# A change to a kernel

A Trainium2 kernel in raw Bass. Each change is traced through the code before it is run; then its result is given, and at the end why.

## The inputs

From the reference program:

~~~python
D_MODEL = 1024
BATCH = 1
SEQ = 2048
DEPTH = 1
DEC_BATCH = 8
DEC_SEQ = 4
PAST_LEN = 8192
PAGE_SIZE = 128
HEAD_DIM = 64
MIX_WIDTH = D_MODEL
N_HEADS_SB = (MIX_WIDTH // HEAD_DIM) // 2
N_HEADS_DIL = MIX_WIDTH // HEAD_DIM - N_HEADS_SB
W_SB = N_HEADS_SB * HEAD_DIM
W_DIL = N_HEADS_DIL * HEAD_DIM
DILATIONS = ((128, 1), (512, 4), (2048, 16))
W_MAX = max(w for w, _ in DILATIONS)
ROT_DIM = HEAD_DIM // 4
ROPE_THETA = 500000.0
Q_BLOCK = 128
PLE_DIM = 256
SB_BIAS_INIT = -8.0
EPS = 1e-6
kernel_name = "hymba_stickbreak_dilated_decoder_step"
_drawn_inputs = setup_inputs
def setup_inputs(seed: int = 0) -> dict:
    key = jax.random.key(seed)
    ks = jax.random.split(key, 24)
    f32 = jnp.float32
    n_pages = PAST_LEN // PAGE_SIZE
    n_used = DEC_BATCH * n_pages
    n_phys = n_used + max(1, n_used // 4)
    n_buf = min(W_MAX, PAST_LEN)
    nrm = lambda k, shp, sc=1.0: jax.random.normal(k, shp, f32) * sc
    page_table = jax.random.permutation(ks[0], n_phys)[:n_used].reshape(DEC_BATCH, n_pages).astype(jnp.int32)
    return {
        "x_prompt": nrm(ks[1], (BATCH, SEQ, D_MODEL)),
        "x_sample": nrm(ks[2], (DEC_BATCH, DEC_SEQ, D_MODEL)),
        "cache_k_sb": nrm(ks[3], (DEPTH, n_phys, PAGE_SIZE, N_HEADS_SB, HEAD_DIM)),
        "cache_v_sb": nrm(ks[4], (DEPTH, n_phys, PAGE_SIZE, N_HEADS_SB, HEAD_DIM)),
        "cache_k_win": nrm(ks[5], (DEPTH, DEC_BATCH, n_buf, N_HEADS_DIL, HEAD_DIM)),
        "cache_v_win": nrm(ks[6], (DEPTH, DEC_BATCH, n_buf, N_HEADS_DIL, HEAD_DIM)),
        "page_table": page_table,
        "p_prompt": nrm(ks[7], (DEPTH, BATCH, SEQ, PLE_DIM)),
        "p_sample": nrm(ks[8], (DEPTH, DEC_BATCH, DEC_SEQ, PLE_DIM)),
        "attn_norm": 1.0 + nrm(ks[9], (DEPTH, D_MODEL), 0.02),
        "w_in": nrm(ks[10], (DEPTH, D_MODEL, 4 * MIX_WIDTH), D_MODEL ** -0.5),
        "sb_bias": SB_BIAS_INIT + nrm(ks[18], (DEPTH, N_HEADS_SB), 0.1),
        "q_norm_dil": 1.0 + nrm(ks[11], (DEPTH, HEAD_DIM), 0.02),
        "k_norm_dil": 1.0 + nrm(ks[12], (DEPTH, HEAD_DIM), 0.02),
        "out_norm_sb": 1.0 + nrm(ks[13], (DEPTH, W_SB), 0.02),
        "out_norm_dil": 1.0 + nrm(ks[14], (DEPTH, W_DIL), 0.02),
        "w_out": nrm(ks[15], (DEPTH, MIX_WIDTH, D_MODEL), MIX_WIDTH ** -0.5),
        "w_ple": nrm(ks[16], (DEPTH, PLE_DIM, D_MODEL), PLE_DIM ** -0.5),
        "w_ple_gate": nrm(ks[17], (DEPTH, D_MODEL, D_MODEL), D_MODEL ** -0.5),
    }
def setup_inputs(seed=0):
    import zlib
    import numpy as np
    out = dict(_drawn_inputs(seed))
    spreads = {}
    factors = {'attn_norm': 2.82,
     'q_norm_dil': 8.0,
     'k_norm_dil': 3.121,
     'out_norm_sb': 8.0,
     'out_norm_dil': 8.0}
    for name, (base, spread) in spreads.items():
        noise = np.random.default_rng([zlib.crc32(name.encode()), seed]).standard_normal(out[name].shape)
        drawn = base * np.exp(spread * noise) if base else spread * noise
        out[name] = __import__('jax').numpy.asarray(drawn.astype(out[name].dtype))
    for name, factor in factors.items():
        out[name] = (out[name] * factor).astype(out[name].dtype)
    return out
~~~

## The kernel

This version passes the check below. Parts that the changes do not touch are left out, as marked.

~~~python
import math
import concourse.bass as bass
from concourse import mybir
from contextlib import ExitStack
F32 = mybir.dt.float32
F32R = mybir.dt.float32r
I32 = mybir.dt.int32
ALU = mybir.AluOpType
ACT = mybir.ActivationFunctionType
AX = mybir.AxisListType
P = 128
D = 1024
# ... lines 13 to 23 left out
KC = D // P
# ... lines 25 to 40 left out
    def sem(self, name):
        self.used.append(self.nc.alloc_semaphore(name=f"{self.tag}_{name}"))
        return self.used[-1]
# ... lines 44 to 54 left out
def hold(eng, sem, value):
    eng.wait_ge(sem, value)
    if not isinstance(value, int):
        eng.sem_inc(TICK[0], 1)
TICK = [None]
def steps(eng, body):
    for item in (0, 1, 2):
        body(item, item % 2, item // 2)
    with eng.Fori(1, TILES // 2 - 1) as o:
# ... lines 64 to 73 left out
def load_prompt_quarter(sp, t, held, p, Q, loaded):
    qk_in = held[:, :].rearrange("p (a n d) -> p a n d", a=2, d=P)
    tiles = slice(Q * TILES // 4, (Q + 1) * TILES // 4)
    for i, src in enumerate((t["q_sb"], flat(t["k_sb_p"]))):
        rows = src.rearrange("(n p) c -> p n c", p=P)
        sp.dma_start(qk_in[:, i, tiles, :], rows[:, tiles, p * P:(p + 1) * P]).then_inc(loaded[Q], 16)
def project(nc, t, half, held, ahead_loaded, pair_loaded):
# ... lines 81 to 86 left out
    with ctx:
        m = Mem(nc, ctx, f"proj{half}")
        w_hi = m.sb("w_hi", [P, KC, GROUPS * W], F32R)
        w_lo = m.sb("w_lo", [P, KC, GROUPS * W], F32R)
        xT_hi = m.sb("xT_hi", [P, 2, KC, P], F32R)
        xT_lo = m.sb("xT_lo", [P, 2, KC, P], F32R)
        out = m.sb("out", [P, 2, GROUPS * W])
        g_attn = m.sb("g_attn", [P, KC])
# ... lines 95 to 109 left out
        w_hi_done = m.sem("w_hi_done")
        w_split = m.sem("w_split")
# ... lines 112 to 134 left out
        stage = out[:, :, :].rearrange("p a (b d) -> p (a b) d", d=D)
# ... lines 136 to 153 left out
        def room(c):
            return next_rows[:, c, :] if c < AHEAD else stage[:, c % 4, :]
        def loaded(eng, c):
            if c < AHEAD:
                eng.wait_ge(ahead_loaded[c], 16)
            else:
                eng.wait_ge(w_loaded[c % 4], 16 * ((c - AHEAD) // 4 + 1))
        def kept(item, slot):
            n = rows_of(item)
            by_chunk = "p (c r) -> p c r"
            hi, lo, scale = t["xT_hi"][bass.ts(item, P), :], t["xT_lo"][bass.ts(item, P), :], t["x_scale"][bass.ts(item, P), :]
            return ((xT_hi[:, slot, :, 0:n].bitcast(F32), hi.rearrange(by_chunk, r=P)[:, :, 0:n]),
                    (xT_lo[:, slot, :, 0:n].bitcast(F32), lo.rearrange(by_chunk, r=P)[:, :, 0:n]),
# ... lines 167 to 169 left out
        def _(sp):
# ... lines 171 to 181 left out
            for c in range(AHEAD, 2 * KC):
                if c >= AHEAD + 4:
                    hold(sp, w_split, c - 3)
# ... lines 185 to 271 left out
        def _(dve):
            dve.wait_ge(norm_loaded, 16)
            def split(c):
                k, cols = c // 2, slice((c % 2) * D, (c % 2 + 1) * D)
                dve.wait_ge(w_hi_done, c + 1)
                nc.vector.scalar_tensor_tensor(out=w_lo[:, k, cols], in0=room(c), scalar=g_attn[:, k:k + 1],
                                               in1=w_hi[:, k, cols].bitcast(F32), op0=ALU.mult,
                                               op1=ALU.subtract).then_inc(w_split, 1)
            def low_parts(item, slot, use):
# ... lines 281 to 283 left out
                for b in range(2):
                    dve.wait_ge(hi_done, 2 * item + b + 1)
                    src = ps_T[:, b, :].rearrange("p (c r) -> p c r", r=P)[:, :, 0:n]
                    nc.vector.tensor_tensor(xT_lo[:, slot, 4 * b:4 * b + 4, 0:n], src,
                                            xT_hi[:, slot, 4 * b:4 * b + 4, 0:n].bitcast(F32),
                                            ALU.subtract).then_inc(lo_done, 1)
            def norm_rotate(item, slot, use):
# ... lines 291 to 312 left out
                nc.vector.tensor_tensor(x1, rt[0:n, 0], rt[0:n, 1], ALU.subtract).then_inc(qk_step, 1)
# ... lines 314 to 319 left out
            split(0)
            split(1)
            if not mixer_b:
                low_parts(0, 0, 0)
            for c in range(2, 2 * KC):
                split(c)
# ... lines 326 to 331 left out
        def _(act):
            load_exp_ln_table(nc, act)
            act.wait_ge(norm_loaded, 16)
            def high_w(c):
                k, cols = c // 2, slice((c % 2) * D, (c % 2 + 1) * D)
                loaded(act, c)
                nc.scalar.activation(w_hi[:, k, cols], room(c), ACT.Copy, scale=g_attn[:, k:k + 1]) \
                    .then_inc(w_hi_done, 1)
            def high_parts(item, slot, use):
# ... lines 341 to 346 left out
                for b in range(2):
                    act.wait_ge(x_turned, 2 * item + b + 1)
                    src = ps_T[:, b, :].rearrange("p (c r) -> p c r", r=P)[:, :, 0:n]
                    nc.scalar.activation(xT_hi[:, slot, 4 * b:4 * b + 4, 0:n], src, ACT.Copy).then_inc(hi_done, 1)
# ... lines 351 to 376 left out
            for c in range(2, 2 * KC):
# ... lines 378 to 380 left out
        def _(pe):
# ... lines 382 to 392 left out
            def body(item, slot, use):
# ... lines 394 to 398 left out
                if first(item):
                    for k in range(KC):
                        pe.wait_ge(w_split, 2 * k + 2)
                        for g in range(GROUPS):
# ... lines 403 to 407 left out
                            mm = nc.tensor.matmul(ps_G[0:n, g, :], xT_lo[:, slot, k, 0:n], w_hi[:, k, cols],
                                                  start=False, stop=(k == KC - 1))
                            if k == KC - 1:
# ... lines 411 to 414 left out
                for g in range(GROUPS):
                    if not first(item):
                        pe.wait_ge(evacuated, GROUPS * item - GROUPS + g + 1)
                    for k in range(KC):
# ... lines 419 to 423 left out
                        mm = nc.tensor.matmul(ps_G[0:n, g, :], xT_lo[:, slot, k, 0:n], w_hi[:, k, cols],
                                              start=False, stop=(k == KC - 1))
# ... lines 426 to 432 left out
def stick_breaking_prompt(nc, t, held, pair_loaded, dil_qk_loaded):
# ... lines 434 to 454 left out
    def scaled_to(g):
        return g + 1 - NQ * (g // NP) - sum(x[2] == 0 for x in STEPS[:g % NP + 1])
    def totals_to(g):
        return g + 1 - NQ * (g // NP) - sum(x[1] == 0 for x in STEPS[:g % NP + 1])
# ... lines 459 to 482 left out
    with ctx:
# ... lines 484 to 502 left out
        sp_ = m.sb("sp", [P, 3, 2, 512])
# ... lines 504 to 540 left out
        def wait_free(eng, g):
            if g < ZS:
                if g > 0:
                    eng.wait_ge(turn_lo, g)
                return
            eng.wait_ge(a_done, g - ZS + 1)
# ... lines 547 to 589 left out
        def _(dve):
# ... lines 591 to 599 left out
            nc.vector.tensor_tensor(bias_lo[:, :], bias[:, :], bias_hi[:, :].bitcast(F32), ALU.subtract).then_inc(set_up, 1)
# ... lines 601 to 608 left out
            def first_fill(n):
                dve.wait_ge(turn_hi, n + 1)
                cols = slice(n * 512, (n + 1) * 512)
                nc.vector.tensor_tensor(T_lo[:, 0, :, cols], Z[:, n + 1, :, :], T_hi[:, 0, :, cols].bitcast(F32),
                                        ALU.subtract).then_inc(turn_lo, 1)
            def fill(g):
# ... lines 615 to 617 left out
                nc.vector.tensor_tensor(T_lo[:, p % 2, :, cols], Z[:, z(g), :, fill_cols(g)],
                                        T_hi[:, p % 2, :, cols].bitcast(F32), ALU.subtract).then_inc(turn_lo, 1)
# ... lines 620 to 629 left out
            def low(g, h):
                c, b = first_col(g), g % 2
                dve.wait_ge(hi_done, 2 * g + h + 1)
                nc.vector.tensor_tensor(sp_lo[:, b, h, c:512], sp_[:, g % 3, h, c:512],
                                        sp_hi[:, b, h, c:512].bitcast(F32), ALU.subtract).then_inc(lo_done, 1)
# ... lines 635 to 832 left out
def load_dilated_qk(sp, t, buf, p, loaded):
    view = buf[:, :].rearrange("p (a n d) -> p a n d", a=2, d=P)
    for i, src in enumerate((t["q_dl"], flat(t["k_win_p"]))):
        sp.dma_start(view[:, i, :, :], src.rearrange("(n p) c -> p n c", p=P)[:, :, p * P:(p + 1) * P]).then_inc(loaded, 16)
# ... lines 837 to 846 left out
def load_paged_constants(sp, t, held, loaded):
# ... lines 848 to 851 left out
    for name, src in (("ident", "ident"), ("own", "own_head4"), ("pick", "pick4"), ("newer", "newer"), ("every", "every"),
                      ("spread", "spread"), ("fresh", "fresh")):
        sp.dma_start(v[name], t[src]).then_inc(loaded, 16)
# ... lines 855 to 858 left out
def dilated_prompt(nc, t, held, dil_qk_loaded, paged_loaded):
# ... lines 860 to 869 left out
    GROUPS = sum(CLOSES)
# ... lines 871 to 881 left out
    def group(g):
        return GROUPS * (g // NI) + sum(CLOSES[:g % NI])
    def opens(g):
        return g % NI == 0 or CLOSES[g % NI - 1]
    def fill_of(g):
        return sum(not c for c in CLOSES[:g % NI])
    def branch(g):
        return NB * (g // NI) + ITEMS[g % NI][0]
    def branch_end(b):
        return NI * (b // NB) + sum(x[0] <= b % NB for x in ITEMS)
# ... lines 892 to 895 left out
    def dmas_to(b):
        return sum(DILS[e % NB] for e in range(b % 2, b + 1, 2))
    def short(g):
        return ITEMS[g % NI][0] == 2
    def shorts(g):
        return sum(short(e) for e in range(g + 1))
    ctx = ExitStack()
    with ctx:
# ... lines 904 to 979 left out
        def _(pool):
            def finish_lse(b):
                pool.wait_ge(ln_done, b + 1)
                nc.gpsimd.tensor_tensor(lse[:, b % 2, :, :], lse[:, b % 2, :, :], keep[:, b % 2, 0, :, :],
                                        ALU.subtract).then_inc(lse_done, 1)
# ... lines 985 to 1030 left out
        def _(dve):
# ... lines 1032 to 1035 left out
            def low(p, f, src):
                dve.wait_ge(turn_hi, FILLS * p + f + 1)
                cols = slice((f % 4) * 512, (f % 4 + 1) * 512)
                nc.vector.tensor_tensor(T_lo[:, p % 2, f // 4, cols], src, T_hi[:, p % 2, f // 4, cols].bitcast(F32),
                                        ALU.subtract).then_inc(turn_lo, 1)
# ... lines 1041 to 1105 left out
        def _(act):
            load_exp_ln_table(nc, act)
            def high(p, f, src):
                act.wait_ge(turned, FILLS * p + f + 1)
                nc.scalar.activation(T_hi[:, p % 2, f // 4, (f % 4) * 512:(f % 4 + 1) * 512], src, ACT.Copy).then_inc(turn_hi, 1)
# ... lines 1111 to 1157 left out
        def _(pe):
# ... lines 1159 to 1172 left out
            def score(g):
# ... lines 1174 to 1183 left out
                hi, lo = (D_hi, D_lo) if br == 1 else (T_hi[:, u, :, :], T_lo[:, u, :, :])
# ... lines 1185 to 1189 left out
                for n, (x, pos, head) in enumerate(blocks(g)):
# ... lines 1191 to 1193 left out
                    for c, (qt, kt) in enumerate(((hi, hi), (lo, hi), (hi, lo))):
# ... lines 1195 to 1253 left out
def stick_breaking_sample(nc, t, held, paged_loaded):
# ... lines 1255 to 1266 left out
    with ctx:
# ... lines 1268 to 1288 left out
        sp_ = m.sb("sp", [P, CK])
# ... lines 1290 to 1368 left out
        def _(dve):
# ... lines 1370 to 1407 left out
            nc.vector.tensor_tensor(an[:, :, :], zn[:, :, :], Sn[:, :, ::-1], ALU.subtract).then_inc(n_step, 1)
# ... lines 1409 to 1444 left out
            def argument(n):
# ... lines 1446 to 1449 left out
                nc.vector.scalar_tensor_tensor(out=a[:, :], in0=Z[:, :], scalar=shift[:, 0:1], in1=S[:, ::-1],
                                               op0=ALU.add, op1=ALU.subtract).then_inc(arg_done, 1)
# ... lines 1452 to 1636 left out
def dilated_sample(nc, t):
# ... lines 1638 to 1644 left out
    with ctx:
# ... lines 1646 to 1700 left out
        def chunk(src, b, c):
            if c == 0:
                return src[b, WIN - 512:WIN, :].rearrange("(n p) c -> p n c", p=P)
            return src[b].rearrange("(p r) c -> p r c", r=16)[:, 0:DEC_S, :]
# ... lines 1705 to 1733 left out
        def keys_to_sbuf(eng, copy, which, st, c):
            for e in range(E):
                for n in range(NA):
                    tt = tile_of(st, c, e, n)
                    if tt % 2 == which:
                        eng.wait_ge(turned, tt + 1)
                        if st > 0:
                            eng.wait_ge(scored, 2 * (st - 1) + c + 1)
# ... lines 1742 to 1787 left out
        def _(act):
            load_exp_ln_table(nc, act)
            def plain(out, src):
                return nc.scalar.activation(out, src, ACT.Copy)
# ... lines 1792 to 1851 left out
                nc.tensor.transpose(ps_T[0:DEC_S, 2, 0:P], s[:, 1024:KEYS], ident[:, :]).then_inc(p_turned, 1)
            def weigh(st):
                for x in range(2):
                    pe.wait_ge(p_copied[x], st + 1)
                pe.wait_ge(v_new_loaded, 16 * (st + 1))
                if st > 0:
                    pe.wait_ge(o_masked, st)
                for e in range(E):
                    nc.tensor.matmul(O[e * C:(e + 1) * C, :], pT_new[:, e * C:(e + 1) * C], v_new[:, e, :], start=True,
                                     stop=False)
                for x in range(NT):
                    if x % NA == 0:
                        pe.wait_ge(v_loaded[x // NA], 16 * E * (st + 1))
                    for e in range(E):
                        mm = nc.tensor.matmul(O[e * C:(e + 1) * C, :], pT[:, x, e * C:(e + 1) * C],
                                              v_in[:, x // NA, e, x % NA, :], start=False, stop=(x == NT - 1))
                mm.then_inc(av_done, 1)
                pe.wait_ge(o_masked, st + 1)
                if st > 0:
                    pe.wait_ge(row_copied, st)
                nc.tensor.matmul(R[0:E * DEC_S, :], pick[:, :], o_own[:, :], start=True, stop=True).then_inc(picked, 1)
            for st in range(STEPS):
                for c in range(2):
                    turn_keys(st, c)
                    score(st, c)
                turn_weights(st)
                weigh(st)
def merge(nc, t):
    PC = PLE // P
    N = TILES + 1
    ctx = ExitStack()
    with ctx:
        m = Mem(nc, ctx, "merge")
        wo_hi, wo_lo = (m.sb(f"wo_{x}", [P, KC, D], F32R) for x in ("hi", "lo"))
        wg_hi, wg_lo = (m.sb(f"wg_{x}", [P, KC, D], F32R) for x in ("hi", "lo"))
        wp_hi, wp_lo = (m.sb(f"wp_{x}", [P, PC, D], F32R) for x in ("hi", "lo"))
        yT_hi, yT_lo = (m.sb(f"yT_{x}", [P, KC, P], F32R) for x in ("hi", "lo"))
        xT_hi, xT_lo = (m.sb(f"xT_{x}", [P, KC, P], F32R) for x in ("hi", "lo"))
        pT_hi, pT_lo = (m.sb(f"pT_{x}", [P, PC, P], F32R) for x in ("hi", "lo"))
        x = m.sb("x", [P, 2, D])
        y = m.sb("y", [P, D])
        out = m.sb("out", [P, D])
        z = m.sb("z", [P, 2, D])
        o = m.sb("o", [P, 2, 4, W])
        lse = m.sb("lse", [P, 2, 3, H])
        top = m.sb("top", [P, H])
        share = m.sb("share", [P, 3, H])
        total = m.sb("total", [P, H])
        p_in = m.sb("p_in", [P, 2, PLE])
        junk = m.sb("junk", [P, W])
        stat = m.sb("stat", [P, 3, 2])
        mhalf = m.sb("mhalf", [P, 2])
        g_out = m.sb("g_out", [P, KC])
        ident = m.sb("ident", [P, P])
        T = m.ps("T", [P, 2, 512])
        Out = m.ps("Out", [P, 2, 512])
        Gate = m.ps("Gate", [P, 2, 512])
        Ple = m.ps("Ple", [P, 2, 512])
        consts = m.sem("consts")
        mhalf_set = m.sem("mhalf_set")
# ... lines 1912 to 1917 stand in the diff
        share_step = m.sem("share_step")
        share_exp = m.sem("share_exp")
        z_exp = m.sem("z_exp")
        silu_step = m.sem("silu_step")
        squared = m.sem("squared")
        mean_done = m.sem("mean_done")
        rms_done = m.sem("rms_done")
        y_done = m.sem("y_done")
        y_turned, y_hi, y_split = m.sem("y_turned"), m.sem("y_hi"), m.sem("y_split")
        x1_turned, x1_hi, x1_split = m.sem("x1_turned"), m.sem("x1_hi"), m.sem("x1_split")
        p_turned, p_hi, p_split = m.sem("p_turned"), m.sem("p_hi"), m.sem("p_split")
        out_done = m.sem("out_done")
        x1_done = m.sem("x1_done")
        gate_done = m.sem("gate_done")
        gate_exp = m.sem("gate_exp")
        gate_ln = m.sem("gate_ln")
        gate_sig = m.sem("gate_sig")
        ple_done = m.sem("ple_done")
        final_step = m.sem("final_step")
        stored = m.sem("stored")
        SH, FS = 10, 4
        def rows_of(i):
            return NS if i == 0 else P
        sets = [(t["w_out"][0], wo_hi, wo_lo, k) for k in range(KC)] \
            + [(t["w_ple_gate"][0], wg_hi, wg_lo, k) for k in range(KC)] \
            + [(t["w_ple"][0], wp_hi, wp_lo, k) for k in range(PC)]
        NW = len(sets)
        def piece(s, g):
            return o[:, s, 2 * g:2 * g + 2, :].rearrange("p b c -> p (b c)")
        rooms = [z[:, 1, :], piece(1, 0), piece(1, 1), out[:, :], x[:, 1, :], piece(0, 0), piece(0, 1), z[:, 0, :]]
        room_of = [0, 1, 2] + [3, 4, 5, 6, 7] * 3
# ... lines 1949 to 1957 stand in the diff
        @block.sync
        def _(sp):
            sp.dma_start(ident[:, :], t["ident"][:, :]).then_inc(consts, 16)
            with nc.allow_non_contiguous_dma(reason="the 1024 weights of the norms, once"):
                for i, n in enumerate(("out_norm_sb", "out_norm_dil")):
                    sp.dma_start(g_out[:, 4 * i:4 * i + 4], t[n][0].rearrange("(c p) -> p c", p=P)).then_inc(consts, 16)
            def load_in(i):
                n, s = rows_of(i), i % 2
                rows = slice((i - 1) * P, i * P)
                if i == 0:
                    srcs = [t["o_sb_s"]] + [t["o_dl_s"]] * 3
                    zs, ls = [t["z_sb_s"], t["z_dl_s"]], t["lse_one"].rearrange("n (b h) -> n b h", h=H)
                else:
                    srcs = [t["o_sb"][rows, :]] + [t["o_dil"][br][rows, :] for br in range(3)]
                    zs = [t["z_sb"][rows, :], t["z_dl"][rows, :]]
                    ls = t["lse_dil"][:, rows, :].rearrange("b n h -> n b h")
                sp.dma_start(lse[0:n, s], ls).then_inc(in_loaded[s], 16)
                for g, src in enumerate(zs):
                    sp.dma_start(z[0:n, s, g * W:(g + 1) * W], src).then_inc(in_loaded[s], 16)
                for g, src in enumerate(srcs):
                    sp.dma_start(o[0:n, s, g, :], src).then_inc(in_loaded[s], 16)
            def load_x(i):
                n = rows_of(i)
                sp.dma_start(x[0:n, i % 2, :], x_s if i == 0 else t["x_prompt"][0][(i - 1) * P:i * P, :]) \
                    .then_inc(x_loaded[i % 2], 16)
            def load_p(i):
                n = rows_of(i)
                sp.dma_start(p_in[0:n, i % 2, :], p_s if i == 0 else t["p_prompt"][0, 0][(i - 1) * P:i * P, :]) \
                    .then_inc(p_loaded[i % 2], 16)
            def load_w(c):
                src, hi, lo, k = sets[c]
                sp.dma_start(stage[c], src[k * P:(k + 1) * P, :]).then_inc(w_loaded[room_of[c]], 16)
            load_in(0)
            for c in range(5):
                load_w(c)
            load_x(0)
            load_p(0)
            load_p(1)
# ... lines 1996 to 2009 stand in the diff
            for i in range(1, N + 2):
                if i >= 2:
                    sp.wait_ge(final_step, FS * (i - 2) + FS)
                    dst = y_s if i == 2 else t["y_prompt"][0][(i - 3) * P:(i - 2) * P, :]
                    sp.dma_start(dst, out[0:rows_of(i - 2), :]).then_inc(stored, 16)
                if 2 <= i < N:
                    load_x(i)
                if i + 1 < N:
                    sp.wait_ge(p_turned, i)
                    load_p(i + 1)
                if i + 3 < N:
                    sp.wait_ge(y_done, 2 * (i + 1) + 2)
                    load_in(i + 3)
            sp.wait_ge(stored, 16 * N)
        @block.gpsimd
        def _(pool):
            nc.gpsimd.memset(mhalf[:, :], -0.5).then_inc(mhalf_set, 1)
# ... lines 2027 to 2032 stand in the diff
                nc.gpsimd.tensor_scalar(stat[0:n, 1, :], stat[0:n, 0, :], 1.0 / W, EPS, ALU.mult, ALU.add) \
                    .then_inc(mean_done, 1)
                pool.wait_ge(mean_done, i + 1)
                nc.gpsimd.tensor_tensor(stat[0:n, 2, :], stat[0:n, 1, :], mhalf[0:n, :], ALU.pow).then_inc(rms_done, 1)
        @block.vector
        def _(dve):
            def split(c):
                src, hi, lo, k = sets[c]
                dve.wait_ge(w_hi_done, c + 1)
                if c < KC:
                    nc.vector.scalar_tensor_tensor(out=lo[:, k, :], in0=stage[c], scalar=g_out[:, k:k + 1],
                                                   in1=hi[:, k, :].bitcast(F32), op0=ALU.mult, op1=ALU.subtract) \
                        .then_inc(w_split, 1)
                else:
                    nc.vector.tensor_tensor(lo[:, k, :], stage[c], hi[:, k, :].bitcast(F32), ALU.subtract) \
                        .then_inc(w_split, 1)
            def prepare(i):
                n, s, sl = rows_of(i), SH * i, i % 2
                dve.wait_ge(in_loaded[sl], 16 * 7 * (i // 2 + 1))
                nc.vector.tensor_tensor(top[0:n], lse[0:n, sl, 0], lse[0:n, sl, 1], ALU.max).then_inc(share_step, 1)
                dve.wait_ge(share_step, s + 1)
                nc.vector.tensor_tensor(top[0:n], top[0:n], lse[0:n, sl, 2], ALU.max).then_inc(share_step, 1)
                dve.wait_ge(share_step, s + 2)
                nc.vector.tensor_tensor(share[0:n], lse[0:n, sl], top[0:n].unsqueeze(1).to_broadcast([n, 3, H]), ALU.subtract) \
                    .then_inc(share_step, 1)
                dve.wait_ge(z_exp, 3 * i + 1)
                nc.vector.tensor_scalar(y[0:n, :], y[0:n, :], BIG, None, ALU.min).then_inc(silu_step, 1)
                dve.wait_ge(share_exp, i + 1)
                nc.vector.tensor_tensor(total[0:n], share[0:n, 0], share[0:n, 1], ALU.add).then_inc(share_step, 1)
                dve.wait_ge(share_step, s + 4)
                nc.vector.tensor_tensor(total[0:n], total[0:n], share[0:n, 2], ALU.add).then_inc(share_step, 1)
                dve.wait_ge(share_step, s + 5)
                nc.vector.reciprocal(total[0:n], total[0:n]).then_inc(share_step, 1)
                dve.wait_ge(share_step, s + 6)
                nc.vector.tensor_tensor(share[0:n], share[0:n], total[0:n].unsqueeze(1).to_broadcast([n, 3, H]), ALU.mult) \
                    .then_inc(share_step, 1)
                dve.wait_ge(share_step, s + 7)
                branches = o[0:n, sl, 1:4, :].rearrange("p b (h d) -> p (b h) d", d=DH)
                nc.vector.tensor_tensor(branches, branches,
                                        share[0:n].rearrange("p b h -> p (b h)").unsqueeze(2).to_broadcast([n, 3 * H, DH]),
                                        ALU.mult).then_inc(share_step, 1)
                dve.wait_ge(share_step, s + 8)
                nc.vector.tensor_tensor(o[0:n, sl, 1, :], o[0:n, sl, 1, :], o[0:n, sl, 2, :], ALU.add).then_inc(share_step, 1)
                dve.wait_ge(share_step, s + 9)
                nc.vector.tensor_tensor(o[0:n, sl, 1, :], o[0:n, sl, 1, :], o[0:n, sl, 3, :], ALU.add).then_inc(share_step, 1)
                dve.wait_ge(z_exp, 3 * i + 2)
                nc.vector.scalar_tensor_tensor(out=y[0:n, :], in0=z[0:n, sl, :], scalar=-1.0, in1=y[0:n, :],
                                               op0=ALU.mult, op1=ALU.max).then_inc(silu_step, 1)
                dve.wait_ge(z_exp, 3 * i + 3)
                nc.vector.tensor_tensor(y[0:n, :], y[0:n, :], z[0:n, sl, :], ALU.mult).then_inc(silu_step, 1)
                dve.wait_ge(rms_done, i + 1)
                dve.wait_ge(silu_step, 3 * i + 3)
                for g in range(2):
                    cols = slice(g * W, (g + 1) * W)
                    nc.vector.scalar_tensor_tensor(out=y[0:n, cols], in0=o[0:n, sl, g, :], scalar=stat[0:n, 2, g:g + 1],
                                                   in1=y[0:n, cols], op0=ALU.mult, op1=ALU.mult).then_inc(y_done, 1)
            def low(i, hi, lo, hi_done, split_done):
                n = rows_of(i)
                for b in range(2):
                    dve.wait_ge(hi_done, 2 * i + b + 1)
                    src = T[:, b, :].rearrange("p (c r) -> p c r", r=P)[:, :, 0:n]
                    nc.vector.tensor_tensor(lo[:, 4 * b:4 * b + 4, 0:n], src, hi[:, 4 * b:4 * b + 4, 0:n].bitcast(F32),
                                            ALU.subtract).then_inc(split_done, 1)
            def low_p(i):
                n = rows_of(i)
                dve.wait_ge(p_hi, i + 1)
                src = T[:, 0, 0:PC * P].rearrange("p (c r) -> p c r", r=P)[:, :, 0:n]
                nc.vector.tensor_tensor(pT_lo[:, :, 0:n], src, pT_hi[:, :, 0:n].bitcast(F32), ALU.subtract).then_inc(p_split, 1)
            def residual(i):
                n = rows_of(i)
                dve.wait_ge(x_loaded[i % 2], 16 * (i // 2) + 16)
                for g in range(2):
                    dve.wait_ge(out_done, 2 * i + g + 1)
                    cols = slice(g * 512, (g + 1) * 512)
                    nc.vector.tensor_tensor(x[0:n, i % 2, cols], x[0:n, i % 2, cols], Out[0:n, g, :], ALU.add) \
                        .then_inc(x1_done, 1)
            def final_min(i):
                n = rows_of(i)
                dve.wait_ge(gate_exp, 2 * i + 2)
                nc.vector.tensor_scalar(out[0:n, :], out[0:n, :], BIG, None, ALU.min).then_inc(final_step, 1)
            def final_max(i):
                n = rows_of(i)
                dve.wait_ge(gate_ln, i + 1)
                nc.vector.scalar_tensor_tensor(out=out[0:n, :], in0=Gate[0:n, :, :].rearrange("p a c -> p (a c)"), scalar=-1.0,
                                               in1=out[0:n, :], op0=ALU.mult, op1=ALU.max).then_inc(final_step, 1)
            def final_sum(i):
                n = rows_of(i)
                dve.wait_ge(ple_done, i + 1)
                dve.wait_ge(gate_sig, i + 1)
                nc.vector.tensor_tensor(out[0:n, :], out[0:n, :], Ple[0:n, :, :].rearrange("p a c -> p (a c)"), ALU.mult) \
                    .then_inc(final_step, 1)
                dve.wait_ge(final_step, FS * i + 3)
                nc.vector.tensor_tensor(out[0:n, :], out[0:n, :], x[0:n, i % 2, :], ALU.add).then_inc(final_step, 1)
            prepare(0)
            for c in range(4):
                split(c)
            low(0, yT_hi, yT_lo, y_hi, y_split)
            for c in range(4, KC):
                split(c)
            prepare(1)
            for i in range(N + 2):
                if 0 <= i - 2:
                    final_min(i - 2)
                    final_max(i - 2)
                if 0 <= i - 1 < N:
                    low(i - 1, xT_hi, xT_lo, x1_hi, x1_split)
                if 0 <= i - 2:
                    final_sum(i - 2)
                if 0 <= i - 1 < N:
                    low_p(i - 1)
# ... lines 2143 to 2156 stand in the diff
                    prepare(i + 2)
        @block.scalar
        def _(act):
            load_exp_ln_table(nc, act)
            act.wait_ge(consts, 48)
            def high_w(c):
                src, hi, lo, k = sets[c]
                act.wait_ge(w_loaded[room_of[c]], 16 * uses_to(c))
                nc.scalar.activation(hi[:, k, :], stage[c], ACT.Copy,
                                     scale=g_out[:, k:k + 1] if c < KC else 1.0).then_inc(w_hi_done, 1)
            def prepare(i):
                n, sl = rows_of(i), i % 2
                act.wait_ge(in_loaded[sl], 16 * 7 * (i // 2 + 1))
                if i > 0:
                    act.wait_ge(y_turned, 2 * i)
                    act.wait_ge(squared, 2 * i)
                    act.wait_ge(mean_done, i)
                nc.scalar.activation(y[0:n, :], z[0:n, sl, :], ACT.Exp, scale=-1.0).then_inc(z_exp, 1)
                nc.scalar.activation(junk[0:n, :], o[0:n, sl, 0, :], ACT.Square, accum_out=stat[0:n, 0, 0:1]).then_inc(squared, 1)
                act.wait_ge(share_step, SH * i + 3)
                nc.scalar.activation(share[0:n], share[0:n], ACT.Exp).then_inc(share_exp, 1)
                act.wait_ge(silu_step, 3 * i + 1)
                nc.scalar.activation(y[0:n, :], y[0:n, :], ACT.Ln, bias=1.0).then_inc(z_exp, 1)
                act.wait_ge(share_step, SH * i + 10)
                act.wait_ge(squared, 2 * i + 1)
                nc.scalar.activation(junk[0:n, :], o[0:n, sl, 1, :], ACT.Square, accum_out=stat[0:n, 0, 1:2]).then_inc(squared, 1)
                act.wait_ge(silu_step, 3 * i + 2)
                nc.scalar.activation(y[0:n, :], y[0:n, :], ACT.Exp, scale=-1.0).then_inc(z_exp, 1)
            def high(i, hi, hi_done, turned):
                n = rows_of(i)
                for b in range(2):
                    act.wait_ge(turned, 2 * i + b + 1)
                    src = T[:, b, :].rearrange("p (c r) -> p c r", r=P)[:, :, 0:n]
                    nc.scalar.activation(hi[:, 4 * b:4 * b + 4, 0:n], src, ACT.Copy).then_inc(hi_done, 1)
            def high_p(i):
                n = rows_of(i)
                act.wait_ge(p_turned, i + 1)
                src = T[:, 0, 0:PC * P].rearrange("p (c r) -> p c r", r=P)[:, :, 0:n]
                nc.scalar.activation(pT_hi[:, :, 0:n], src, ACT.Copy).then_inc(p_hi, 1)
            def gate_in(i):
                n = rows_of(i)
# ... lines 2198 to 2204 stand in the diff
                        .then_inc(gate_exp, 1)
            def gate_log(i):
                n = rows_of(i)
                act.wait_ge(final_step, FS * i + 1)
                nc.scalar.activation(out[0:n, :], out[0:n, :], ACT.Ln, bias=1.0).then_inc(gate_ln, 1)
            def gate_out(i):
                n = rows_of(i)
                act.wait_ge(final_step, FS * i + 2)
                nc.scalar.activation(out[0:n, :], out[0:n, :], ACT.Exp, scale=-1.0).then_inc(gate_sig, 1)
            prepare(0)
            for c in range(4):
                high_w(c)
            high(0, yT_hi, y_hi, y_turned)
            for c in range(4, KC):
                high_w(c)
            prepare(1)
            for i in range(N + 2):
                if 0 <= i - 2:
                    gate_log(i - 2)
                if 0 <= i - 1 < N:
                    high(i - 1, xT_hi, x1_hi, x1_turned)
                if 0 <= i - 2:
                    gate_out(i - 2)
                if 0 <= i - 1 < N:
                    high_p(i - 1)
                if i == 0:
                    for c in range(KC, KC + 2):
                        high_w(c)
                if i == 1:
                    prepare(2)
                if i + 1 < N:
                    high(i + 1, yT_hi, y_hi, y_turned)
                if i == 0:
                    for c in range(KC + 2, NW):
                        high_w(c)
                if 0 < i < N - 2:
                    prepare(i + 2)
                if 0 <= i - 1 < N:
                    gate_in(i - 1)
        @block.tensor
        def _(pe):
            def split_product(dst, n, xh, xl, wh, wl, chunks, g, split_from=None):
# ... lines 2247 to 2253 stand in the diff
                return mm
            def turn(src, n, b, chunks, turned):
                for c in range(chunks):
                    k = 4 * b + c
                    tr = nc.tensor.transpose(T[:, b, c * P:c * P + n], src[:, k * P:(k + 1) * P], ident[0:n, 0:n])
                tr.then_inc(turned, 1)
            def turn_y(i):
                n = rows_of(i)
                for b in range(2):
                    pe.wait_ge(y_done, 2 * i + b + 1)
                    if i == 1:
                        pe.wait_ge(y_split, b + 1)
                    elif i > 1:
                        if b == 0:
                            pe.wait_ge(p_split, i - 1)
                        else:
                            pe.wait_ge(x1_split, 2 * i - 2)
                    turn(y[0:n, :], n, b, 4, y_turned)
            def turn_x1(i):
                n = rows_of(i)
                pe.wait_ge(x1_done, 2 * i + 2)
                for b in range(2):
                    if i + 1 < N:
                        pe.wait_ge(y_split, 2 * i + 3 + b)
                    elif b == 0:
                        pe.wait_ge(p_split, i)
                    else:
                        pe.wait_ge(x1_split, 2 * i)
                    turn(x[0:n, i % 2, :], n, b, 4, x1_turned)
            def turn_p(i):
                n = rows_of(i)
                pe.wait_ge(p_loaded[i % 2], 16 * (i // 2) + 16)
                pe.wait_ge(x1_split, 2 * i + 1)
                turn(p_in[0:n, i % 2, :], n, 0, PC, p_turned)
            def project_out(i, g):
                n = rows_of(i)
                if g == 0:
                    pe.wait_ge(y_split, 2 * i + 2)
                if i > 0:
                    pe.wait_ge(x1_done, 2 * i - 1 + g)
                split_product(Out, n, yT_hi, yT_lo, wo_hi, wo_lo, KC, g, 0 if i == 0 and g == 0 else None).then_inc(out_done, 1)
            def gate_ple(i):
                n = rows_of(i)
                pe.wait_ge(x1_split, 2 * i + 2)
                if i > 0:
                    pe.wait_ge(final_step, FS * i - 2)
                for g in range(2):
                    split_product(Gate, n, xT_hi, xT_lo, wg_hi, wg_lo, KC, g, KC if i == 0 and g == 0 else None) \
# ... lines 2302 to 2308 stand in the diff
                    mm = split_product(Ple, n, pT_hi, pT_lo, wp_hi, wp_lo, PC, g)
                mm.then_inc(ple_done, 1)
            pe.wait_ge(consts, 48)
            turn_y(0)
            for i in range(N + 1):
                if i >= 1:
                    turn_x1(i - 1)
                if i < N:
                    project_out(i, 0)
                if i >= 1:
                    turn_p(i - 1)
                if i < N:
                    project_out(i, 1)
                if i + 1 < N:
                    turn_y(i + 1)
                if i >= 1:
                    gate_ple(i - 1)
def build(nc, t):
    for name, shape in (("q_sb", [SEQ, W]), ("z_sb", [SEQ, W]), ("q_dl", [SEQ, W]), ("z_dl", [SEQ, W]),
                        ("q_sb_s", [NS, W]), ("z_sb_s", [NS, W]), ("q_dl_s", [NS, W]), ("z_dl_s", [NS, W]),
                        ("o_sb", [SEQ, W]), ("o_dil", [3, SEQ, W]), ("lse_dil", [3, SEQ, H]),
                        ("o_sb_s", [NS, W]), ("o_dl_s", [NS, W]),
                        ("xT_hi", [(TILES + 1) * P, D]), ("xT_lo", [(TILES + 1) * P, D]),
                        ("x_scale", [(TILES + 1) * P, 1])):
        t[name] = nc.dram_tensor(f"scratch_{name}", shape, F32).ap()
    with nc.semaphore("tick") as tick:
        TICK[0] = tick
        ahead_loaded = [nc.alloc_semaphore(name=f"ahead_loaded{c}") for c in range(4)]
        pair_loaded = [nc.alloc_semaphore(name=f"pair_loaded{x}") for x in range(4)]
        dil_qk_loaded = nc.alloc_semaphore(name="dil_qk_loaded")
        paged_loaded = nc.alloc_semaphore(name="paged_loaded")
        with nc.sbuf_tensor("held", [P, 2 * TILES * P], F32) as held:
            project(nc, t, 0, held, ahead_loaded, pair_loaded)
            project(nc, t, 1, held, ahead_loaded, pair_loaded)
            stick_breaking_prompt(nc, t, held, pair_loaded, dil_qk_loaded)
            dilated_prompt(nc, t, held, dil_qk_loaded, paged_loaded)
            stick_breaking_sample(nc, t, held, paged_loaded)
        nc.clear_and_free_semaphores([dil_qk_loaded, paged_loaded] + ahead_loaded + pair_loaded)
        nc.all_engine_barrier()
        dilated_sample(nc, t)
        merge(nc, t)
INPUTS = ["x_prompt", "x_sample", "cache_k_sb", "cache_v_sb", "cache_k_win", "cache_v_win", "page_table",
          "p_prompt", "p_sample", "attn_norm", "w_in", "sb_bias", "q_norm_dil", "k_norm_dil", "out_norm_sb",
          "out_norm_dil", "w_out", "w_ple", "w_ple_gate"]
OUTPUTS = [("y_prompt", (1, SEQ, D)), ("y_sample", (DEC_B, DEC_S, D)),
           ("k_sb_p", (1, 1, SEQ, H, DH)), ("v_sb_p", (1, 1, SEQ, H, DH)),
           ("k_sb_s", (1, DEC_B, DEC_S, H, DH)), ("v_sb_s", (1, DEC_B, DEC_S, H, DH)),
           ("k_win_p", (1, 1, SEQ, H, DH)), ("v_win_p", (1, 1, SEQ, H, DH)),
           ("k_win_s", (1, DEC_B, WIN, H, DH)), ("v_win_s", (1, DEC_B, WIN, H, DH))]
def shape_constants():
    import numpy as np
    f32 = np.float32
    k, q = np.arange(P)[:, None], np.arange(P)[None, :]
    inv = np.power(f32(500000.0), -(np.arange(ROT // 2, dtype=f32) * f32(2.0) / f32(ROT))).astype(f32)
    pos = np.concatenate([np.resize(PAGES * PAGE + np.arange(DEC_S), P), np.arange(SEQ)]).astype(f32)
    ang = (pos[:, None] * inv[None, :]).astype(f32)
    rope = np.concatenate([np.cos(ang), np.sin(ang)], 1).astype(f32).reshape(TILES + 1, P, ROT)
    out = {"ident": np.eye(P, dtype=f32), "rope": rope}
    out["suffix"] = np.stack([-(k >= q).astype(f32), -np.ones((P, P), f32)])
    q, k = np.arange(P)[:, None], np.arange(P)[None, :]
    own = np.where(k <= q, 0.0, NEG)
    before = np.where(k >= q, 0.0, NEG)
# ... lines 2371 to 2413 left out
~~~

## The check

Each version is built for the chip and then run in the instruction-level simulator with its race detector on. The run must end, and the outputs must be finite and agree with the reference within bounds. A version can fail by a data race, a semaphore race, a deadlock, NaN or inf, wrong values, a read of memory that it has not written, or a refusal by the build. The simulator fills memory that was never written with NaN and refuses most reads of bytes that still belong to an earlier tile.

## Change 1, to the kernel above

~~~diff
--- before.py
+++ after.py
@@ -1912,6 +1912,7 @@
         w_loaded = m.sems("w_loaded", 8)
         w_hi_done = m.sem("w_hi_done")
         w_split = m.sem("w_split")
+        w_split_pool = m.sem("w_split_pool")
         in_loaded = m.sems("in_loaded", 2)
         x_loaded = m.sems("x_loaded", 2)
         p_loaded = m.sems("p_loaded", 2)
@@ -1949,9 +1950,16 @@
         stage = [rooms[r] for r in room_of]
         def uses_to(c):
             return room_of[:c + 1].count(room_of[c])
-        def split_before(c):
-            earlier = [e for e in range(c) if room_of[e] == room_of[c]]
-            return earlier[-1] + 1 if earlier else 0
+        def on_pool(c):
+            return c > KC and c % 2 == 1
+        def wait_split(eng, c):
+            n = sum(on_pool(e) for e in range(c + 1))
+            if on_pool(c):
+                eng.wait_ge(w_split_pool, n)
+            else:
+                eng.wait_ge(w_split, c + 1 - n)
+        def user_before(c):
+            return max(e for e in range(c) if room_of[e] == room_of[c])
         x_s, p_s = t["x_sample"].rearrange("b s d -> (b s) d"), t["p_sample"][0].rearrange("b s d -> (b s) d")
         y_s = t["y_sample"].rearrange("b s d -> (b s) d")
         block = ctx.enter_context(nc.Block())
@@ -1996,14 +2004,15 @@
             sp.wait_ge(y_done, 2)
             for c in range(5, KC):
                 load_w(c)
-            sp.wait_ge(w_split, 3)
+            wait_split(sp, 2)
             load_in(1)
             for c in range(KC, NW):
-                sp.wait_ge(w_split, split_before(c))
+                wait_split(sp, user_before(c))
                 load_w(c)
-            sp.wait_ge(w_split, 15)
+            wait_split(sp, 14)
             load_x(1)
-            sp.wait_ge(w_split, NW)
+            for c in range(15, NW):
+                wait_split(sp, c)
             load_in(2)
             sp.wait_ge(y_done, 4)
             load_in(3)
@@ -2027,6 +2036,13 @@
             pool.wait_ge(mhalf_set, 1)
             for i in range(N):
                 n = rows_of(i)
+                if i == 2:
+                    for c in range(KC, NW):
+                        if on_pool(c):
+                            src, hi, lo, k = sets[c]
+                            pool.wait_ge(w_hi_done, c + 1)
+                            nc.gpsimd.tensor_tensor(lo[:, k, :], stage[c], hi[:, k, :].bitcast(F32), ALU.subtract) \
+                                .then_inc(w_split_pool, 1)
                 pool.wait_ge(squared, 2 * i + 2)
                 if i > 0:
                     pool.wait_ge(y_done, 2 * i)
@@ -2143,14 +2159,16 @@
                 if i == 0:
                     residual(0)
                     for c in range(KC, KC + 2):
-                        split(c)
+                        if not on_pool(c):
+                            split(c)
                 if i == 1:
                     prepare(2)
                 if i + 1 < N:
                     low(i + 1, yT_hi, yT_lo, y_hi, y_split)
                 if i == 0:
                     for c in range(KC + 2, NW):
-                        split(c)
+                        if not on_pool(c):
+                            split(c)
                 if 0 < i < N:
                     residual(i)
                 if 0 < i < N - 2:
@@ -2198,7 +2216,7 @@
                 if i > 0:
                     act.wait_ge(stored, 16 * i)
                 else:
-                    act.wait_ge(w_split, NW)
+                    wait_split(act, 13)
                 for g in range(2):
                     act.wait_ge(gate_done, 2 * i + g + 1)
                     nc.scalar.activation(out[0:n, g * 512:(g + 1) * 512], Gate[0:n, g, :], ACT.Exp, scale=-1.0) \
@@ -2247,7 +2265,7 @@
                 cols = slice(g * 512, (g + 1) * 512)
                 for k in range(chunks):
                     if split_from is not None:
-                        pe.wait_ge(w_split, split_from + k + 1)
+                        wait_split(pe, split_from + k)
                     nc.tensor.matmul(dst[0:n, g, :], xh[:, k, 0:n], wh[:, k, cols], start=(k == 0), stop=False)
                     nc.tensor.matmul(dst[0:n, g, :], xh[:, k, 0:n], wl[:, k, cols], start=False, stop=False)
                     mm = nc.tensor.matmul(dst[0:n, g, :], xl[:, k, 0:n], wh[:, k, cols], start=False, stop=(k == chunks - 1))
@@ -2302,7 +2320,8 @@
                         .then_inc(gate_done, 1)
                 pe.wait_ge(p_split, i + 1)
                 if i == 0:
-                    pe.wait_ge(w_split, NW)
+                    for c in range(2 * KC, NW):
+                        wait_split(pe, c)
                 if i > 0:
                     pe.wait_ge(final_step, FS * i - 1)
                 for g in range(2):
~~~

### Trace

1. The diff, in order.
 - `w_split_pool`: one new semaphore in `merge`.
 - `split_before` gives way to `on_pool`, `wait_split` and `user_before`, over `room_of` and the two split counters.
 - Sync: the waits ahead of `load_in(1)`, `load_w(8..17)`, `load_x(1)` and `load_in(2)` change.
 - GpSimd: at `i == 2` it issues `tensor_tensor` for the pool pieces, reading `stage[c]` and `hi`, writing `lo`.
 - Vector: two loops skip the pool pieces.
 - Scalar: `gate_in(0)` waits through `wait_split(act, 13)`.
 - Tensor: `split_product` and `gate_ple(0)` wait through `wait_split`.

2. Constants. `KC` is 8, `PC` is 256/128 = 2, so `NW` is 18. `return c > KC and c % 2 == 1` selects 9, 11, 13, 15, 17. Vector keeps 0 to 8, 10, 12, 14, 16, thirteen pieces. `room_of` is 0,1,2, then 3..7 three times: room 3 (`out`) serves 3, 8, 13; room 4 (`x[:,1]`) 4, 9, 14; room 5 (`piece(0,0)`) 5, 10, 15; room 6 (`piece(0,1)`) 6, 11, 16; room 7 (`z[:,0]`) 7, 12, 17.

3. Are the thresholds exact? For c = 8, n = 0, so `w_split` >= 9, the ninth Vector split. For c = 10, n = 1, value 10. For 12, n = 2, value 11. For 14, n = 3, value 12. For 16, n = 4, value 13, the final total. Pool pieces 9, 11, 13, 15, 17 give 1 to 5. Each value equals the ordinal of its piece on its engine. No remaining wait asks `w_split` for 18, since all three `NW` waits were replaced.

4. Does a staging reload overwrite bytes still being read? `user_before(c)` is c-5 for c from 8. Load 8 waits `w_split` 4; load 12 waits 8; load 13 waits 9 (piece 8). Load 14 waits pool 1 (piece 9), load 15 waits `w_split` 10, load 16 waits pool 2, load 17 waits `w_split` 11. The Scalar read of the same room is covered because either splitter waits `w_hi_done` at c + 1 first. The `w_loaded` increment for 14 therefore also comes after Scalar's wait for 32 on room 4. Closed, semaphore included.

5. The row loads. `load_in(1)` overwrites rooms 0 to 2, whose only users are 0, 1, 2; `wait_split(sp, 2)` is `w_split` >= 3. `load_x(1)` overwrites room 4, last user 14, waited as 12; piece 9 was already finished before load 14. `load_in(2)` overwrites rooms 5, 6, 7, last users 15, 16, 17. The loop `for c in range(15, NW)` waits pool 4, `w_split` 13, pool 5. The earlier `y_done` 2 still protects item 0's rows. Closed.

6. `out` is the less obvious buffer: `gate_in(0)` writes it while GpSimd may read it for piece 13. `wait_split(act, 13)` has n = 3 and waits `w_split_pool` >= 3. That is the completion of piece 13, the third pool split. Earlier users 3 and 8 finished before their rooms were reloaded. Vector first touches `out` in `final_min(0)`, after `gate_exp` 2. Closed.

7. Do the matmuls see finished low halves? In `gate_ple(0)`, g = 0, `split_from` is 8, so k = 0 waits `w_split` 9, k = 1 waits pool 1, k = 2 waits `w_split` 10, and k = 7 waits pool 4. Group g = 1 follows on the same engine. Ahead of `Ple`, c = 16 and 17 wait `w_split` 13 and pool 5. `project_out(0, 0)` has c = 0 to 7, values 1 to 8, unchanged.

8. Can pool count n arrive before its piece is done? Each increment sits on the `tensor_tensor` itself. The Trainium skill's GPSIMD Engine Reference says an instruction completes only when all eight cores report, and each core goes on to the next after finishing its own share. An earlier split thus cannot complete after a later one. The warning on that page about reads of another core's partitions applies to partition-crossing reads; these splits keep partitions aligned and never read one another's output. Their inputs come from DMA and Scalar, behind `w_hi_done`.

9. Is there a cycle? GpSimd finishes trip i = 1 first: that needs `squared` 4, `y_done` 2 and the mean, from `prepare(0)` and `prepare(1)`, both issued by Scalar and Vector before their main loops. `prepare(1)` needs only `load_in(1)`, behind `w_split` 3. Next, piece 9 waits `w_hi_done` 10. Scalar issues pieces 8 and 9 at i = 0, then `high(1, ...)`, which needs Tensor's `turn_y(1)`; that depends on `project_out(0, ...)` and `y_done` 4, not on any pool split. Scalar goes on with 10 to 17.

10. Following the reload chain: Scalar's piece 14 needs load 14, needing pool split 9, which is available by step 9. Load 16 needs split 11, whose own load 11 waited only on piece 6. Load 17 needs Vector split 12. Vector at i = 0 runs `residual(0)`, split 8, `low(1)`, then 10, 12, 14, 16, waiting on Scalar only. Pool split 17 then follows high piece 17. Sync issues `load_in(2)` afterwards, and `prepare(2)` runs at i = 1 on both engines. GpSimd serves trip 2's mean after its splits, and none of its splits needs `prepare(2)`, `gate_in(0)` or a Tensor result of trip 1. No cycle. The last trips carry no new code.

11. Operands. `tensor_tensor` has all operands in SBUF, 128 partitions by 1024 elements, so the no-PSUM rule for GpSimd is met. The inputs are float32 `stage[c]` and `hi[...].bitcast(F32)`; the output `lo` is F32R, the same dtypes as Vector's form. The Trainium skill does not say that GpSimd treats an F32R output differently, and the printed GpSimd calls write only F32, so a small doubt remains. Pieces c >= 8 have scale 1.0 on Scalar, so plain subtraction without `g_out` is the right formula. Variable `n` in the pool trip is not rebound by the inserted loop.

12. Port sharing with Vector costs time: the SBUF page of the Trainium skill describes the lock as blocking, not corrupting. One more semaphore is small growth.

13. Forecast: a pass. The riskiest new access is GpSimd's late read of `out` for piece 13 against Scalar's gate write, closed by `wait_split(act, 13)`, pool >= 3. The residual risk is the F32R output on GpSimd.

Verdict before the run: it passes the check (chance of passing: 88 in 100).

### Result

The version passed the check. It also gave the right result on a Trainium2 chip.

## Why change 1 passed

A near version deadlocked:

~~~text
DeadlockException: Deadlock detected!
simulate(): machine quiescent with 44 timeline(s) still parked — deadlock:
  core 0 I-28102: parked on SemWait { wait: SyncWait { sync_type: semaphore, id: 144, ant_name: Some("merge_final_step"), wait_mode: sem_ge_imm, wait_value: Some(4), wait_reg: None }, receive_overhead_ns: 0 }
  core 0 I-28309: parked on SemWait { wait: SyncWait { sync_type: semaphore, id: 124, ant_name: Some("merge_squared"), wait_mode: sem_ge_imm, wait_value: Some(10), wait_reg: None }, receive_overhead_ns: 8 }
[cut]
~~~

From that version to this one:

~~~diff
--- before.py
+++ after.py
@@ -2217,5 +2217,5 @@
                     act.wait_ge(stored, 16 * i)
                 else:
-                    act.wait_ge(w_split, NW)
+                    wait_split(act, 13)
                 for g in range(2):
                     act.wait_ge(gate_done, 2 * i + g + 1)
~~~

`w_split` used to count all 18 pieces; now Vector increments it for 0 to 8, 10, 12, 14, 16, which makes 13, and GpSimd raises `w_split_pool` to 5. The easiest break is a wait that still expects the old total. `wait_split(act, 13)` gives `w_split_pool` >= 3, which piece 13 meets.

The near version kept `act.wait_ge(w_split, NW)`, which asks for 18 from a counter that stops at 13. Scalar stops in `gate_in(0)`, after `prepare(0)` to `prepare(3)`, so `squared` ends at 8. The message shows a wait for `merge_squared` 10, which matches GpSimd's `2 * i + 2` at i = 4. It also shows `merge_final_step` 4, which matches Sync's first output store, likely. The shown message cuts off before any Scalar wait, but the differing line fixes the cause. The rule comes from the code: a wait must not exceed the increments left on its semaphore.

The `out` buffer has a second guard: `gate_done` 1 comes only after Tensor's g = 0 waits through piece 15. A version without the Scalar wait is not run. The simulator passed the version and the chip gave the right result.

The trace in hindsight. Step 3 decided it: thirteen Vector pieces, "all three `NW` waits were replaced"; step 6 read the critical Scalar line. Its thresholds recount correctly.

Step 6 is false in "Vector first touches `out` in `final_min(0)`": Vector's `split` reads `out` as `stage[3]` and `stage[8]`. It also leaves out the `gate_done` path that orders piece 13.

Step 9 is false in "`prepare(1)` needs only `load_in(1)`": Scalar's part also waits for `y_turned` 2, `squared` 2 and `mean_done` 1, and Vector's part for `rms_done` 2. None of these needs a pool split, since GpSimd issues its splits at trip 2, so the conclusion stands.

Step 10 is false in "waiting on Scalar only": `residual(0)` waits for `x_loaded` from Sync and `out_done` from Tensor. Neither needs a pool split, so its conclusion stands.

The chip result settles step 11's doubt about F32R output on GpSimd for this form.

To carry over. When part of a loop's increments moves to a second semaphore, recount the final total of each and check every wait on the old one, on all engines, for a value it can no longer reach.
